# A change to a kernel

A Trainium2 kernel in raw Bass. Each change is traced through the code before it is run; then its result is given, and at the end why.

## The inputs

From the reference program:

~~~python
D_MODEL = 1024
BATCH = 1
SEQ = 256
DEPTH = 2
MLA_HEADS = 6
MLA_NOPE = 64
MLA_ROPE = 32
MLA_V = 64
MLA_Q_RANK = 256
MLA_KV_RANK = 128
MLA_WIDTH = MLA_HEADS * MLA_V
LRU_WIDTH = 384
LRU_BLOCKS = 6
LRU_BLOCK = LRU_WIDTH // LRU_BLOCKS
LRU_C = 8.0
CONV_WIDTH = 4
CONV_PAD = (1, 2)
SWA_Q_HEADS = 4
SWA_KV_HEADS = 2
SWA_HEAD_DIM = 64
SWA_WINDOW = 128
SWA_WIDTH = SWA_Q_HEADS * SWA_HEAD_DIM
MIX_WIDTH = MLA_WIDTH + LRU_WIDTH + SWA_WIDTH
BLOCK_Q = 128
ROPE_THETA = 10000.0
EPS = 1e-6
NEG_BIG = -1e30
IN_SPLITS = (MLA_Q_RANK, MLA_KV_RANK, MLA_ROPE,
             SWA_WIDTH, SWA_KV_HEADS * SWA_HEAD_DIM, SWA_KV_HEADS * SWA_HEAD_DIM,
             LRU_WIDTH, LRU_WIDTH)
IN_WIDTH = 1696
PEER_HEADS = 8
PEER_NKEYS = 128
PEER_EXPERTS = PEER_NKEYS * PEER_NKEYS
PEER_DKEY = 256
PEER_TOPK = 16
PEER_CHUNK = 128
kernel_name = 'hybrid_mla_rglru_swa_peer_encoder'
~~~

The reference program's inputs, by name, type and shape:

~~~text
x: float32 [1, 256, 1024]
positions: int32 [1, 256]
norm_mix: float32 [2, 1024]
w_in: float32 [2, 1024, 1696]
q_norm: float32 [2, 256]
w_uq: float32 [2, 256, 576]
kv_norm: float32 [2, 128]
w_ukv: float32 [2, 128, 768]
conv_w: float32 [2, 4, 384]
conv_b: float32 [2, 384]
lru_wa: float32 [2, 2, 6, 64, 64]
lru_ba: float32 [2, 2, 6, 64]
lru_wx: float32 [2, 2, 6, 64, 64]
lru_bx: float32 [2, 2, 6, 64]
lru_lambda: float32 [2, 2, 384]
swa_sink: float32 [2, 4]
grp_norm: float32 [2, 1024]
w_out: float32 [2, 1024, 1024]
norm_ffn: float32 [2, 1024]
peer_wq: float32 [2, 1024, 2048]
peer_subkeys: float32 [2, 2, 128, 128]
peer_u: float32 [2, 16384, 1024]
peer_v: float32 [2, 16384, 1024]
norm_final: float32 [1024]
~~~

## The kernel

This version passes the check below. Parts that the changes do not touch are left out, as marked.

~~~python
from contextlib import ExitStack
import numpy as np
import concourse.bass as bass
from concourse import mybir
EPS = 1e-6
NEG_BIG = -1e30
P = 128
D = 1024
DC = D // P
SEQ = 256
NT = SEQ // P
DEPTH = 2
H_MLA, NOPE, ROPE, V_MLA = 6, 64, 32, 64
QK = NOPE + ROPE
Q_RANK, KV_RANK = 256, 128
MLA_W = H_MLA * V_MLA
LRU_W = 384
LC = LRU_W // P
LRU_C = 8.0
HALO = 3
H_SWA, KV_SWA, HD = 4, 2, 64
SWA_W = H_SWA * HD
WINDOW = 128
IN_A = Q_RANK + KV_RANK + ROPE + SWA_W + 2 * KV_SWA * HD
IN_W = IN_A + 2 * LRU_W
SQ0 = Q_RANK + KV_RANK + ROPE
# ... lines 27 to 40 left out
I32 = mybir.dt.int32
# ... lines 42 to 45 left out
ROUND = 1.5 * 2.0 ** 23
TWO_PI_1, TWO_PI_2 = 6.28125, 0.00193500518798828125
TWO_PI_3 = 2 * np.pi - TWO_PI_1 - TWO_PI_2
PI_IN = 3.1415925
C_ID, C_IOTA, C_INV, C_MASK = 0, 128, 256, 304
C_EPS = C_MASK + NT * SEQ
C_W = C_EPS + 1
NF = HD // 2 + ROPE // 2
V_NMIX, V_NFFN, V_QN, V_KVN, V_GRP = 0, 8, 16, 18, 19
V_CW, V_CB, V_BA, V_BX, V_LAM, V_SINK = 27, 39, 42, 48, 54, 60
V_W = 64
def encoder(nc, x_in, pos_in, const_in, vec_in, w_in, w_uq, w_ukv, w_lru, w_out, w_q, sub_k,
            peer_u, peer_v, norm_f, x_spill, gates_dram, out):
    ctx = ExitStack()
    with ctx:
        def sem(name):
            return ctx.enter_context(nc.semaphore(name))
        base_byte = -(-nc.sbuf_base // 32) * 32
        ctx.enter_context(nc.sbuf_tensor("arena", [P, 53200], F32))
        def at(name, word, shape, dt=F32):
            return nc.alloc_sbuf_tensor_at(name, shape, dt, offset=base_byte + 4 * word)
        const = at("const", 0, [P, C_W])
        cos = at("cos", 824, [P, NT, NF])
        sin = at("sin", 920, [P, NT, NF])
        vec = at("vec", 1016, [P, V_W])
        skT = at("skT", 1080, [P, 2, NK])
        stat = at("stat", 1336, [P, 256])
        x = at("x", 1600, [P, NT, D])
        xT = at("xT", 3648, [P, DC, SEQ])
        mixT = at("mixT", 5696, [P, DC, SEQ])
        ARENA_A = 7744
        ARENA_B = ARENA_A + 32768
        win_a = at("win_a", ARENA_A, [P, DC, IN_A])
        win_b = at("win_b", ARENA_A + DC * IN_A, [P, DC, 2 * LRU_W])
        wq = at("wq", ARENA_A, [P, 2 * PH, DC, P])
        wout = at("wout", ARENA_A + 16384, [P, DC, D])
        wuq = at("wuq", ARENA_A + 24576, [P, 2, H_MLA * QK])
        wukv = at("wukv", ARENA_A + 25728, [P, H_MLA * (NOPE + V_MLA)])
        wlru = at("wlru", ARENA_A + 26496, [P, 12, P])
        xs = at("xs", ARENA_A + 28032, [P, NT, D])
        ropeA = at("ropeA", ARENA_A + 28032, [P, 384])
        ropeB = at("ropeB", ARENA_A + 28032 + 384, [P, 384])
        ones = at("ones", ARENA_A + 32384, [P, P])
        qb = at("qb", ARENA_A + 30080, [P, NT, H_MLA, QK])
# ... lines 90 to 94 left out
        xc = at("xc", ARENA_A + 784, [P, LC, SEQ])
        lr = at("lr", ARENA_A + 1552, [P, 2, LC, SEQ])
        li = at("li", ARENA_A + 3088, [P, 2, LC, SEQ])
        la = at("la", ARENA_A + 4624, [P, 2, LC, SEQ])
        lt = at("lt", ARENA_A + 6160, [P, 2, LC, SEQ])
        proj = at("proj", ARENA_B, [P, NT, IN_A])
        cT = at("cT", ARENA_B + 1856, [P, 3, SEQ])
        qkT = at("qkT", ARENA_B + 2624, [P, H_MLA, 2 * SEQ])
        vb = at("vb", ARENA_B + 5696, [P, NT, H_MLA, V_MLA])
        sT = at("sT", ARENA_B + 6464, [P, 6, SEQ])
# ... lines 105 to 110 left out
        x_back = at("x_back", ARENA_B, [P, NT, D])
# ... lines 112 to 129 left out
        x_lo = at("x_lo", 3648, [P, DC, SEQ], F32R)
        x_hi = at("x_hi", 5696, [P, DC, SEQ], F32R)
        bank = [ctx.enter_context(nc.psum_tensor(f"bank{b}", [P, 512], F32)) for b in range(8)]
# ... lines 133 to 144 stand in the diff
        s_nf, s_spill, s_back, s_out = sem("ld_nf"), sem("spilled"), sem("x_back"), sem("stored")
        ld_raw = [sem(f"ld_raw{s}") for s in range(RAWS)]
        zeroed, ones_ready = sem("zeroed"), sem("ones_ready")
        ang_ready, trig = sem("ang_ready"), sem("trig")
        x_ready, rms_ready, xs_ready, xT_ps, xT_ready = (
            sem(n) for n in ("x_ready", "rms_ready", "xs_ready", "xT_ps", "xT_ready"))
        proj_ps, proj_a, proj_d, lru_ps, lx_ready, lg_ready = (
            sem(n) for n in ("proj_ps", "proj_a", "proj_d", "lru_ps", "lx_ready", "lg_ready"))
        c_rms, cn_ready, cT_ps, cT_ready, q_ps, kv_ps, q_nope, q_rope, kv_a, k_rope, s_rope = (
# ... lines 154 to 167 stand in the diff
        xhi_ready, xlo_ready, one_eq, one_j_ready, one_i_ready, gate_ps, gate_ready = (
            sem(n) for n in ("xhi_ready", "xlo_ready", "one_eq", "one_j_ready", "one_i_ready", "gate_ps", "gate_ready"))
        hi_done, lo_done, blk_done, gelu_done, pf_done, p_hi, p_lo = (
            sem(n) for n in ("hi_done", "lo_done", "blk_done", "gelu_done", "pf_done", "p_hi", "p_lo"))
# ... lines 172 to 176 left out
        GB = GT // 2
        U_LOW = (HK - NG) // 4
        TURNS = HK // 4
        def lru_bank(j):
# ... lines 181 to 192 stand in the diff
                if lay == 0:
                    sp.dma_start(vec[:], vec_in[lay]).then_inc(s_vec, 16)
                    for c in range(DC):
                        sp.dma_start(win_a[:, c], w_in[lay, :, c * IN_A:(c + 1) * IN_A]).then_inc(s_win_a, 16)
                    sp.dma_start(win_b[:], w_in[lay, :, DC * IN_A:]).then_inc(s_win_b, 16)
                else:
                    sp.wait_ge(p_lo, halves(lay, 0) * HK // 2)
                sp.dma_start(wuq[:], w_uq[lay]).then_inc(s_wuq, 16)
                sp.dma_start(wukv[:], w_ukv[lay]).then_inc(s_wukv, 16)
                sp.wait_ge(zeroed, lay + 1)
                sp.dma_start(wlru[0:64, :, 0:64], w_lru[lay, 0:64]).then_inc(s_lru, 16)
                sp.dma_start(wlru[64:P, :, 64:P], w_lru[lay, 64:P]).then_inc(s_lru, 16)
                sp.dma_start(wout[:], w_out[lay]).then_inc(s_wout, 16)
                sp.dma_start(skT[:], sub_k[lay]).then_inc(s_sk, 16)
# ... lines 207 to 215 stand in the diff
                for half in range(2):
                    for table, run in ((peer_u, 0), (peer_v, HK)):
                        first = 1 if half == 0 and run == 0 else 0
# ... lines 219 to 244 left out
                        elif half and lay + 1 < DEPTH:
# ... lines 246 to 254 left out
                            sp.dma_start(win_b[:], w_in[lay + 1, :, DC * IN_A:]).then_inc(s_win_b, 16)
# ... lines 256 to 260 left out
                sp.dma_start(x_back[:], x_spill).then_inc(s_back, 16)
# ... lines 262 to 264 left out
            sp.dma_start(out, xs[:]).then_inc(s_out, 16)
            sp.wait_ge(s_out, 16)
        @block.tensor
        def _(pe):
# ... lines 269 to 281 stand in the diff
                pe.wait_ge(s_win_a, 16 * DC * (lay + 1))
                pe.wait_ge(xT_ready, 8 * (2 * lay + 1))
                HALF = IN_A // 2
                for n in range(NT):
                    for half in range(2):
                        for c in range(DC):
# ... lines 288 to 290 left out
                pe.wait_ge(s_win_b, 16 * (lay + 1))
# ... lines 292 to 303 left out
                pe.wait_ge(s_wuq, 16 * (lay + 1))
# ... lines 305 to 312 left out
                pe.wait_ge(lg_ready, 3 * (lay + 1))
                pe.wait_ge(s_wukv, 16 * (lay + 1))
                W3 = 3 * (NOPE + V_MLA)
                for n in range(NT):
# ... lines 317 to 322 stand in the diff
                pe.wait_ge(k_rope, 2 * (lay + 1))
                for h in range(H_MLA):
                    if h >= 4:
                        pe.wait_ge(qk_ready, H_MLA * lay + h - 3)
                    for w, src in enumerate((qb, kb)):
                        for n in range(NT):
# ... lines 329 to 351 stand in the diff
                        if h < H_MLA:
                            q_, k_ = qkT[0:QK, h, n * P:(n + 1) * P], qkT[0:QK, h, SEQ:]
                        else:
                            g = h - H_MLA
                            q_, k_ = sT[0:HD, g, n * P:(n + 1) * P], sT[0:HD, H_SWA + g // 2, :]
                        last = mm(bank[h % 2][:, n * SEQ:(n + 1) * SEQ], q_, k_, start=True, stop=True)
                    last.then_inc(sc_ps, 1)
                def transpose_p(h):
                    pe.wait_ge(p_ready, NH * lay + h + 1)
                    if h >= 2:
                        pe.wait_ge(pt_ready, NH * lay + h - 1)
# ... lines 363 to 367 left out
                def weigh_v(h):
                    pe.wait_ge(pt_ready, NH * lay + h + 1)
                    if h >= 2:
                        pe.wait_ge(o_done, NH * lay + h - 1)
                    for n in range(NT):
                        for kt in range(NT):
                            if h < H_MLA:
                                v_ = vb[:, kt, h, :]
                            else:
                                g = (h - H_MLA) // 2
                                v_ = proj[:, kt, SV0 + g * HD:SV0 + (g + 1) * HD]
                            last = mm(bank[6 + h % 2][:, n * HD:(n + 1) * HD],
                                      prT[:, h % 2, (kt * NT + n) * P:(kt * NT + n + 1) * P], v_,
                                      start=kt == 0, stop=kt == NT - 1)
                    last.then_inc(o_ps, 1)
                pe.wait_ge(qk_ready, H_MLA * (lay + 1))
                scores(0)
                for h in range(NH):
                    if h + 1 < NH:
                        scores(h + 1)
# ... lines 388 to 413 stand in the diff
                pe.wait_ge(s_sk, 16 * (lay + 1))
                pe.wait_ge(s_wq1, 16 * (lay + 1))
                def key_scores(i):
# ... lines 417 to 503 left out
                    for s in range(4):
                        v_block(s, V + HK - 4 + s, R + HK // 2 - 2 + s // 2, last_block=half == 1 and s == 3)
        @block.scalar
# ... lines 507 to 517 stand in the diff
                    for c in (2 * b, 2 * b + 1):
# ... lines 519 to 527 stand in the diff
                af(stat[:, 16:22], vec[:, V_LAM:V_LAM + 6], ACT.Abs)
# ... lines 529 to 534 stand in the diff
                    af(proj[:, 0, half * HALF:(half + 1) * HALF], bank[half][:, 0:HALF],
                       ACT.Copy).then_inc(proj_a, 1)
                act.wait_ge(proj_d, 2 * (lay + 1))
                act.drain()
                for w, (c0, c1) in enumerate(((0, Q_RANK), (Q_RANK, KR0))):
                    for n in range(NT):
                        af(xs[:, 0, 0:c1 - c0], proj[:, n, c0:c1], ACT.Square,
                           accum_out=stat[:, 4 + 2 * w + n:5 + 2 * w + n])
                        act.drain()
                af(stat[:, 8:10], stat[:, 4:6], ACT.Sqrt, bias=eps, scale=1.0 / Q_RANK)
                af(stat[:, 10:12], stat[:, 6:8], ACT.Sqrt, bias=eps, scale=1.0 / KV_RANK).then_inc(c_rms, 1)
# ... lines 546 to 550 left out
                for j in range(3):
                    g = V_QN + j if j < 2 else V_KVN
                    af(cT[:, j, :], bank[j // 2][:, (j % 2) * SEQ:(j % 2 + 1) * SEQ], ACT.Copy,
                       scale=vec[:, g:g + 1]).then_inc(cT_ready, 1)
                for n in range(NT):
                    for half in range(2):
                        act.wait_ge(q_ps, 4 * lay + 2 * n + half + 1)
                        b = bank[2 * n + half][:, 0:3 * QK].rearrange("p (h d) -> p h d", h=3)
                        af(qb[:, n, 3 * half:3 * half + 3, 0:NOPE], b[:, :, 0:NOPE], ACT.Copy).then_inc(q_nope, 1)
                for n in range(NT):
                    for half in range(2):
                        act.wait_ge(kv_ps, 4 * lay + 2 * n + half + 1)
# ... lines 563 to 585 stand in the diff
                    if h >= 2:
                        act.wait_ge(pt_ps, NH * lay + h - 1)
                    for n in range(NT):
                        src = bank[h % 2] if h < H_MLA else sw
                        last = af(pr[:, h % 2, n * SEQ:(n + 1) * SEQ], src[:, n * SEQ:(n + 1) * SEQ], ACT.Exp,
                                  bias=stat[:, 84 + 2 * h + n:85 + 2 * h + n],
                                  scale=QK ** -0.5 if h < H_MLA else 1.0,
                                  accum_out=stat[:, 104 + 2 * h + n:105 + 2 * h + n])
                        if h >= H_MLA:
                            g = V_SINK + h - H_MLA
# ... lines 596 to 618 stand in the diff
                    act.wait_ge(ld_raw[s], ld)
                    if type(q) is not int or q > 1:
                        act.wait_ge(blk_done, q - 1)
                    af(hl[s % 2][:, 0], raw[:, s], ACT.Copy).then_inc(hi_done, 1)
# ... lines 623 to 627 left out
                def activate(s, q, i):
                    act.wait_ge(blk_done, q + 1)
                    af(act_g[:, bass.ds(i * SEQ, SEQ)], bank[4 + s % 2][:, 0:SEQ], ACT.Gelu).then_inc(gelu_done, 1)
                def copy_gates(s, g, t0, stored):
                    for b in range(2):
# ... lines 633 to 635 left out
                        src = bank[6 + b][:].rearrange("p (t i) -> p t i", t=GB)
# ... lines 637 to 714 left out
            rms(2 * DEPTH)
        @block.vector
        def _(dve):
# ... lines 718 to 727 stand in the diff
                    dve.wait_ge(xT_ps, 4 * o_ + b + 1)
                    for c in (2 * b, 2 * b + 1):
                        ts(xT[:, c, :], bank[4 + b][:, (c % 2) * SEQ:(c % 2 + 1) * SEQ],
                           vec[:, gain + c:gain + c + 1], None, ALU.mult).then_inc(xT_ready, 1)
            def rotate(out1, out2, src, trig_n, heads, half):
                c0 = 0 if half == HD // 2 else HD // 2
                shape = [P, heads, 2, half]
                a = ropeA[:, 0:heads * 2 * half].rearrange("p (h w d) -> p h w d", h=heads, w=2)
                b = ropeB[:, 0:heads * 2 * half].rearrange("p (h w d) -> p h w d", h=heads, w=2)
                cs, sn = (t[:, trig_n, c0:c0 + half].unsqueeze(1).unsqueeze(1).broadcast_to(shape)
                          for t in (cos, sin))
                tt(a, src, cs, ALU.mult)
                tt(b, src, sn, ALU.mult)
                dve.drain()
                tt(out1, a[:, :, 0], b[:, :, 1], ALU.subtract)
# ... lines 743 to 772 stand in the diff
                u, z, z2, q, s8, n8 = (stat[:, 16 + 6 * k:22 + 6 * k] for k in (0, 3, 4, 5, 1, 2))
                ts(z, u, 2.0, None, ALU.add)
                dve.drain()
                v.reciprocal(z, z)
# ... lines 777 to 782 left out
                for k in range(8, 0, -1):
                    dve.drain()
                    stt(q, q, 1.0 / (2 * k + 1), z2, ALU.add, ALU.mult)
                ts(s8, vec[:, V_LAM:V_LAM + 6], -LRU_C, 0.0, ALU.mult, ALU.max)
                dve.drain()
                stt(q, q, 1.0, z, ALU.add, ALU.mult)
# ... lines 789 to 796 stand in the diff
                    cp(proj[:, 1, half * HALF:(half + 1) * HALF], bank[2 + half][:, 0:HALF]).then_inc(proj_d, 1)
                dve.wait_ge(lru_ps, 6 * (lay + 1))
                v.memset(lxp[:, :, 0:1], 0.0)
                v.memset(lxp[:, :, SEQ + 1:], 0.0)
                for c in range(LC):
                    cp(lxp[:, c, 1:SEQ + 1], lru_bank(c)).then_inc(lx_ready, 1)
# ... lines 803 to 811 left out
                dve.wait_ge(trig, 2)
                for n in range(NT):
                    src = proj[:, n, SQ0:SV0].rearrange("p (h w d) -> p h w d", h=6, w=2)
                    rotate(src[:, :, 0], src[:, :, 1], src, n, 6, HD // 2).then_inc(s_rope, 1)
                for n in range(NT):
                    src = proj[:, n, KR0:KR0 + ROPE].rearrange("p (h w d) -> p h w d", h=1, w=2)
# ... lines 818 to 831 stand in the diff
                        src = lxp[:, c, k:k + SEQ]
                        if k == 0:
                            last = ts(xc[:, c], src, w_, vec[:, V_CB + c:V_CB + c + 1], ALU.mult, ALU.add)
                        else:
                            last = stt(xc[:, c], src, w_, xc[:, c], ALU.mult, ALU.add)
# ... lines 837 to 845 stand in the diff
                    nm = stat[:, 84 + 2 * h:86 + 2 * h]
                    mx = stat[:, 64 + 2 * h:66 + 2 * h]
                    if h < H_MLA:
                        v.reduce_max(mx, bank[h % 2][:].rearrange("p (n k) -> p n k", n=NT), AX.X)
                        dve.drain()
                        ts(nm, mx, -QK ** -0.5, None, ALU.mult).then_inc(negm, 1)
                    else:
                        if h > H_MLA:
                            dve.wait_ge(p_ready, NH * lay + h)
# ... lines 855 to 860 left out
                def copy_pT(h):
# ... lines 862 to 864 left out
                    cp(prT[:, h % 2, :], bank[2 + h % 2][:]).then_inc(pt_ready, 1)
                def norm_o(h):
                    dve.wait_ge(o_ps, NH * lay + h + 1)
                    s_ = stat[:, 104 + 2 * h:106 + 2 * h]
# ... lines 869 to 873 left out
                    for n in range(NT):
                        last = ts(o[:, n, h * HD:(h + 1) * HD], bank[6 + h % 2][:, n * HD:(n + 1) * HD],
                                  stat[:, 104 + 2 * h + n:105 + 2 * h + n], None, ALU.mult)
                    last.then_inc(o_done, 1)
# ... lines 878 to 900 stand in the diff
                    dve.drain()
                    tt(f[0], f[0], lg[:].rearrange("p c t -> p (c t)"), ALU.mult)
                    dve.drain()
                    tt(lt[:, 0].rearrange("p c t -> p (c t)"), f[0], f[0], ALU.mult).then_inc(osq_ready, 1)
                row_max(0)
                for h in range(NH):
                    if h + 1 < NH:
                        row_max(h + 1)
# ... lines 909 to 936 stand in the diff
                for n in range(NT):
# ... lines 938 to 947 stand in the diff
                    dve.wait_ge(hi_done, q + 1)
                    tt(hl[s % 2][:, 1], raw[:, s], hl[s % 2][:, 0], ALU.subtract).then_inc(lo_done, 1)
                def top16(val, idx, src, work):
                    v.max(val[:, 0:8], src)
# ... lines 952 to 1106 left out
                        if s == 1:
                            split_p(1, R + HK // 2 - 1, HK - 2)
                dve.wait_ge(blk_done, q0(lay + 1, 0))
                dve.wait_ge(s_back, 16 * (lay + 1))
# ... lines 1111 to 1119 stand in the diff
            for n in range(NT):
                tt(xs[:, n, :], xs[:, n, :], norm_fb[:], ALU.mult).then_inc(final, 1)
        @block.gpsimd
        def _(pool):
            for lay in range(DEPTH):
                if lay:
# ... lines 1126 to 1131 stand in the diff
                    if i >= 2:
                        pool.wait_ge(top2, PH * lay + i - 1)
                    for a0, a1, nb, c0 in ((0, PA, TOP, 0), (PA, TOP, PB, PA * TOP)):
                        sh = [P, NT, a1 - a0, nb]
# ... lines 1136 to 1150 left out
def kernel(**inputs):
# ... lines 1152 to 1159 left out
    const = np.zeros((P, C_W), np.float32)
# ... lines 1161 to 1168 left out
    vec = np.concatenate(
# ... lines 1170 to 1197 left out
~~~

## The check

Each version is built for the chip and then run in the instruction-level simulator with its race detector on. The run must end, and the outputs must be finite and agree with the reference within bounds. A version can fail by a data race, a semaphore race, a deadlock, NaN or inf, wrong values, a read of memory that it has not written, or a refusal by the build. The simulator fills memory that was never written with NaN and refuses most reads of bytes that still belong to an earlier tile.

## Change 1, to the kernel above

~~~diff
--- before.py
+++ after.py
@@ -133,12 +133,12 @@
         ident = const[:, C_ID:C_ID + P]
         iota = const[:, C_IOTA:C_IOTA + NK]
         eps = const[:, C_EPS:C_EPS + 1]
-        ang = at("ang", ARENA_B, [P, 5, NT, NF])
-        posi = at("posi", ARENA_B + 600, [P, NT], I32)
-        posf = at("posf", ARENA_B + 608, [P, NT])
+        ang = at("ang", ARENA_B + 12096, [P, 5, NT, NF])
+        posi = at("posi", ARENA_B + 12576, [P, NT], I32)
+        posf = at("posf", ARENA_B + 12584, [P, NT])
         norm_fb = at("norm_fb", ARENA_A, [P, D])
-        s_const, s_pos, s_x, s_vec, s_win_a, s_win_b, s_wuq, s_wukv, s_lru, s_wout, s_wq1, s_wq0, s_sk = (
-            sem("ld_" + n) for n in ("const", "pos", "x", "vec", "win_a", "win_b", "wuq", "wukv", "lru",
+        s_const, s_pos, s_x0, s_x1, s_vec, s_win_a, s_win_b, s_wuq, s_wukv, s_lru, s_wout, s_wq1, s_wq0, s_sk = (
+            sem("ld_" + n) for n in ("const", "pos", "x0", "x1", "vec", "win_a", "win_b", "wuq", "wukv", "lru",
                                      "wout", "wq1", "wq0", "sk"))
         final = sem("final")
         gates_out, gates_back = [sem(f"gates_out{s}") for s in range(2)], sem("gates_back")
@@ -154,14 +154,14 @@
             sem(n) for n in ("c_rms", "cn_ready", "cT_ps", "cT_ready", "q_ps", "kv_ps", "q_nope", "q_rope",
                              "kv_a", "k_rope", "s_rope"))
         qk_ps, qk_ready, sT_ps, sT_ready = (sem(n) for n in ("qk_ps", "qk_ready", "sT_ps", "sT_ready"))
-        lam_u, lam_ready, xc_ready, gates_ps, gates_ready, a_ready, t_ready, bq_ready, b_root = (
+        lam_u, lam_ready, xc_ready, gates_ps, gates_ready, a_ready, ix_ready, aix_ready, b_root, b_ready = (
             sem(n) for n in ("lam_u", "lam_ready", "xc_ready", "gates_ps", "gates_ready", "a_ready",
-                             "t_ready", "bq_ready", "b_root"))
+                             "ix_ready", "aix_ready", "b_root", "b_ready"))
         osq_ready, osum_ps, orms = sem("osq_ready"), sem("osum_ps"), sem("orms")
         sc_ps, negm, p_ready, pt_ps, pt_ready, o_ps, o_done = (
             sem(n) for n in ("sc_ps", "negm", "p_ready", "pt_ps", "pt_ready", "o_ps", "o_done"))
-        o_rms, on_ready, oT_ps, mix_a, mix_d, out_ps, x_mid = (
-            sem(n) for n in ("o_rms", "on_ready", "oT_ps", "mix_a", "mix_d", "out_ps", "x_mid"))
+        o_rms, on_ready, oT_ps, mix_a, mix_d, out_ps = (
+            sem(n) for n in ("o_rms", "on_ready", "oT_ps", "mix_a", "mix_d", "out_ps"))
         ph_q, ph_qT, ph_s, top1, cand_ready, top2, ge_in, ge_out, eg_ready, egT_ps, egT_ready = (
             sem(n) for n in ("ph_q", "ph_qT", "ph_s", "top1", "cand_ready", "top2", "ge_in", "ge_out",
                              "eg_ready", "egT_ps", "egT_ready"))
@@ -181,12 +181,14 @@
             c = j % LC
             return bank[4 + 2 * (j // LC) + c // 2][:, (c % 2) * SEQ:(c % 2 + 1) * SEQ]
         def mix_bank(j):
-            b, w = (j // 2, j % 2) if j < 3 else (2, j - 3)
+            b, w = (4 + j // 2, j % 2) if j < 3 else (6, j - 3)
             return bank[b][:, w * SEQ:(w + 1) * SEQ]
+        osum = bank[5][:, SEQ:]
         block = ctx.enter_context(nc.Block())
         @block.sync
         def _(sp):
-            sp.dma_start(x[:], x_in).then_inc(s_x, 16)
+            for n, s_ in enumerate((s_x0, s_x1)):
+                sp.dma_start(x[:, n], x_in[:, n]).then_inc(s_, 16)
             sp.dma_start(const[:], const_in).then_inc(s_const, 16)
             sp.dma_start(posi[:], pos_in).then_inc(s_pos, 16)
             for lay in range(DEPTH):
@@ -207,9 +209,9 @@
                 sp.wait_ge(lru_ps, 6 * (lay + 1))
                 sp.wait_ge(proj_ps, 4 * (lay + 1))
                 sp.dma_start(wq[:, PH:], w_q[lay, :, PH:]).then_inc(s_wq1, 16)
-                sp.wait_ge(mix_d, 5 * (lay + 1))
+                sp.wait_ge(mix_d, 5 * lay + 3)
                 sp.dma_start(wq[:, 0:PH], w_q[lay, :, 0:PH]).then_inc(s_wq0, 16)
-                sp.wait_ge(x_mid, 4 * (lay + 1))
+                sp.wait_ge(x_ready, 4 * lay + 2)
                 sp.dma_start(x_spill, x[:]).then_inc(s_spill, 16)
                 for s in range(RAWS):
                     sp.dma_start(raw[:, s], peer_u[lay, s]).then_inc(ld_raw[s], 16)
@@ -269,13 +271,13 @@
             mm = nc.tensor.matmul
             tr = nc.tensor.transpose
             def transpose_x(o_):
-                pe.wait_ge(xs_ready, 2 * (o_ + 1))
-                for c in range(DC):
-                    b, w = bank[4 + c // 2], (c % 2) * SEQ
-                    for n in range(NT):
+                for n in range(NT):
+                    pe.wait_ge(xs_ready, 2 * o_ + n + 1)
+                    for c in range(DC):
+                        b, w = bank[4 + c // 2], (c % 2) * SEQ
                         last = tr(b[:, w + n * P:w + (n + 1) * P], xs[:, n, c * P:(c + 1) * P], ident)
-                    if c % 2:
-                        last.then_inc(xT_ps, 1)
+                        if c % 2 and n:
+                            last.then_inc(xT_ps, 1)
             pe.wait_ge(s_const, 16)
             for lay in range(DEPTH):
                 transpose_x(2 * lay)
@@ -317,6 +319,15 @@
                     for half in range(2):
                         mm(bank[4 + 2 * n + half][:, 0:W3], cT[:, 2, n * P:(n + 1) * P],
                            wukv[:, half * W3:(half + 1) * W3], start=True, stop=True).then_inc(kv_ps, 1)
+                pe.wait_ge(xc_ready, lay + 1)
+                pe.wait_ge(s_lru, 32 * (lay + 1))
+                for g in range(12):
+                    if g % 2 == 0 and g < 8:
+                        pe.wait_ge(kv_a, 4 * lay + g // 2 + 1)
+                    elif g % 2 == 0:
+                        pe.wait_ge(gates_ready, 12 * lay + g - 6)
+                    mm(bank[4 + (g // 2) % 4][:, (g % 2) * SEQ:(g % 2 + 1) * SEQ], wlru[:, g, :],
+                       xc[:, g % LC, :], start=True, stop=True).then_inc(gates_ps, 1)
                 pe.wait_ge(q_nope, 4 * (lay + 1))
                 pe.wait_ge(q_rope, 4 * (lay + 1))
                 pe.wait_ge(kv_a, 4 * (lay + 1))
@@ -329,23 +340,21 @@
                             last = tr(bank[h % 4][0:QK, w * SEQ + n * P:w * SEQ + (n + 1) * P],
                                       src[:, n, h, :], ident)
                     last.then_inc(qk_ps, 1)
-                pe.wait_ge(s_rope, 2 * (lay + 1))
-                for j in range(H_SWA + KV_SWA):
-                    for n in range(NT):
-                        last = tr(bank[4 + j // 2][0:HD, (j % 2) * SEQ + n * P:(j % 2) * SEQ + (n + 1) * P],
-                                  proj[:, n, SQ0 + j * HD:SQ0 + (j + 1) * HD], ident)
-                    if j % 2:
-                        last.then_inc(sT_ps, 1)
-                pe.wait_ge(xc_ready, lay + 1)
-                pe.wait_ge(s_lru, 32 * (lay + 1))
-                pe.wait_ge(sT_ready, 3 * (lay + 1))
-                for g in range(12):
-                    if g >= 4:
-                        pe.wait_ge(gates_ready, 12 * lay + 2 * (g // 2) - 2)
-                    mm(bank[4 + (g // 2) % 2][:, (g % 2) * SEQ:(g % 2 + 1) * SEQ], wlru[:, g, :],
-                       xc[:, g % LC, :], start=True, stop=True).then_inc(gates_ps, 1)
+                def windowed_T(k):
+                    if k == 0:
+                        pe.wait_ge(s_rope, 2 * (lay + 1))
+                        pe.wait_ge(gates_ready, 12 * (lay + 1))
+                    if k == 2:
+                        pe.wait_ge(sT_ready, 3 * lay + 1)
+                    for j in (2 * k, 2 * k + 1):
+                        for n in range(NT):
+                            last = tr(bank[4 + k % 2][0:HD, (j % 2) * SEQ + n * P:(j % 2) * SEQ + (n + 1) * P],
+                                      proj[:, n, SQ0 + j * HD:SQ0 + (j + 1) * HD], ident)
+                    last.then_inc(sT_ps, 1)
                 NH = H_MLA + H_SWA
                 def scores(h):
+                    if h == H_MLA:
+                        pe.wait_ge(sT_ready, 3 * (lay + 1))
                     if h >= 2:
                         pe.wait_ge(p_ready, NH * lay + h - 1)
                     for n in range(NT):
@@ -388,26 +397,42 @@
                     transpose_p(h)
                     if h:
                         weigh_v(h - 1)
-                weigh_v(NH - 1)
+                    if 1 <= h < 4:
+                        windowed_T(h - 1)
                 pe.wait_ge(ones_ready, lay + 1)
                 pe.wait_ge(osq_ready, lay + 1)
                 for c in range(LC):
-                    last = mm(bank[4][:, 0:SEQ], ones[:], lt[:, 0, c, :], start=c == 0, stop=c == LC - 1)
+                    last = mm(osum, ones[:], lt[:, 0, c, :], start=c == 0, stop=c == LC - 1)
                 last.then_inc(osum_ps, 1)
-                pe.wait_ge(on_ready, 2 * (lay + 1))
-                for j in range(5):
+                def mixed_T(blocks):
+                    for j in blocks:
+                        for n in range(NT):
+                            last = tr(mix_bank(j)[:, n * P:(n + 1) * P],
+                                      o[:, n, j * P:(j + 1) * P], ident)
+                    last.then_inc(oT_ps, 1)
+                pe.wait_ge(on_ready, 2 * lay + 1)
+                mixed_T((0, 1, 2))
+                weigh_v(NH - 1)
+                def out_chunk(n, half, c):
+                    return mm(bank[2 * n + half][:], mixT[:, c, n * P:(n + 1) * P],
+                              wout[:, c, half * 512:(half + 1) * 512], start=c == 0, stop=c == DC - 1)
+                pe.wait_ge(s_wout, 16 * (lay + 1))
+                for c in range(6):
+                    if c < 3:
+                        pe.wait_ge(mix_a, 3 * lay + c + 1)
+                    else:
+                        pe.wait_ge(mix_d, 5 * lay + c - 2)
                     for n in range(NT):
-                        last = tr(mix_bank(j)[:, n * P:(n + 1) * P],
-                                  o[:, n, j * P:(j + 1) * P], ident)
-                last.then_inc(oT_ps, 1)
+                        for half in range(2):
+                            out_chunk(n, half, c)
+                    if c == 3:
+                        pe.wait_ge(on_ready, 2 * (lay + 1))
+                        mixed_T((3, 4))
                 pe.wait_ge(mix_d, 5 * (lay + 1))
-                pe.wait_ge(mix_a, 3 * (lay + 1))
-                pe.wait_ge(s_wout, 16 * (lay + 1))
                 for n in range(NT):
                     for half in range(2):
-                        for c in range(DC):
-                            last = mm(bank[4 + 2 * n + half][:], mixT[:, c, n * P:(n + 1) * P],
-                                      wout[:, c, half * 512:(half + 1) * 512], start=c == 0, stop=c == DC - 1)
+                        for c in (6, 7):
+                            last = out_chunk(n, half, c)
                         last.then_inc(out_ps, 1)
                 transpose_x(2 * lay + 1)
                 pe.wait_ge(xT_ready, 8 * (2 * lay + 2))
@@ -507,11 +532,15 @@
         def _(act):
             af = nc.scalar.activation
             def rms(o_):
-                act.wait_ge(x_ready, 4 * (o_ + 1))
-                for n in range(NT):
+                for n in range(NT):
+                    if o_:
+                        act.wait_ge(x_ready, 2 * (o_ - 1) + n + 1)
+                    else:
+                        act.wait_ge((s_x0, s_x1)[n], 16)
                     af(xs[:, n, :], x[:, n, :], ACT.Square, accum_out=stat[:, n:n + 1])
-                act.drain()
-                af(stat[:, 2:4], stat[:, 0:2], ACT.Sqrt, bias=eps, scale=1.0 / D).then_inc(rms_ready, 1)
+                    act.drain()
+                    af(stat[:, 2 + n:3 + n], stat[:, n:n + 1], ACT.Sqrt, bias=eps,
+                       scale=1.0 / D).then_inc(rms_ready, 1)
             def copy_xT(o_, gain):
                 for b in (0, 2):
                     act.wait_ge(xT_ps, 4 * o_ + b + 1)
@@ -519,9 +548,6 @@
                         af(xT[:, c, :], bank[4 + b][:, (c % 2) * SEQ:(c % 2 + 1) * SEQ], ACT.Copy,
                            scale=vec[:, gain + c:gain + c + 1]).then_inc(xT_ready, 1)
             act.wait_ge(s_const, 16)
-            act.wait_ge(ang_ready, 1)
-            af(sin[:], ang[:, 1], ACT.Sin).then_inc(trig, 1)
-            af(cos[:], ang[:, 2], ACT.Sin).then_inc(trig, 1)
             for lay in range(DEPTH):
                 rms(2 * lay)
                 act.wait_ge(s_vec, 16 * (lay + 1))
@@ -529,6 +555,10 @@
                 act.drain()
                 af(stat[:, 16:22], stat[:, 16:22], ACT.Exp, scale=-1.0).then_inc(lam_u, 1)
                 copy_xT(2 * lay, V_NMIX)
+                if lay == 0:
+                    act.wait_ge(ang_ready, 1)
+                    af(sin[:], ang[:, 1], ACT.Sin).then_inc(trig, 1)
+                    af(cos[:], ang[:, 2], ACT.Sin).then_inc(trig, 1)
                 HALF = IN_A // 2
                 for half in range(2):
                     act.wait_ge(proj_ps, 4 * lay + half + 1)
@@ -563,23 +593,23 @@
                         b = bank[4 + 2 * n + half][:, 0:3 * (NOPE + V_MLA)].rearrange("p (h d) -> p h d", h=3)
                         af(kb[:, n, 3 * half:3 * half + 3, 0:NOPE], b[:, :, 0:NOPE], ACT.Copy)
                         af(vb[:, n, 3 * half:3 * half + 3, :], b[:, :, NOPE:], ACT.Copy).then_inc(kv_a, 1)
-                for h in range(H_MLA):
-                    act.wait_ge(qk_ps, H_MLA * lay + h + 1)
-                    af(qkT[0:QK, h, :], bank[h % 4][0:QK, :], ACT.Copy).then_inc(qk_ready, 1)
                 for g in range(12):
                     d, kind, c = g // 6, (g // 3) % 2, g % 3
                     act.wait_ge(gates_ps, 12 * lay + 2 * (g // 2) + 2)
                     v0 = (V_BX if kind else V_BA) + 3 * d + c
-                    af((li if kind else lr)[:, d, c, :], bank[4 + (g // 2) % 2][:, (g % 2) * SEQ:(g % 2 + 1) * SEQ],
+                    af((li if kind else lr)[:, d, c, :], bank[4 + (g // 2) % 4][:, (g % 2) * SEQ:(g % 2 + 1) * SEQ],
                        ACT.Sigmoid, bias=vec[:, v0:v0 + 1]).then_inc(gates_ready, 1)
-                act.drain()
+                for h in range(H_MLA):
+                    act.wait_ge(qk_ps, H_MLA * lay + h + 1)
+                    af(qkT[0:QK, h, :], bank[h % 4][0:QK, :], ACT.Copy).then_inc(qk_ready, 1)
                 act.wait_ge(lam_ready, lay + 1)
-                for g in range(6):
-                    last = af(la[:, g // 3, g % 3, :], lr[:, g // 3, g % 3, :], ACT.Exp, scale=stat[:, 28 + g:29 + g])
-                last.then_inc(a_ready, 1)
-                for g in range(6):
-                    last = af(lr[:, g // 3, g % 3, :], lr[:, g // 3, g % 3, :], ACT.Tanh, scale=stat[:, 22 + g:23 + g])
-                last.then_inc(t_ready, 1)
+                def square_o(w, c0, c1):
+                    for n in range(NT):
+                        af(xs[:, 0, 0:c1 - c0], o[:, n, c0:c1], ACT.Square,
+                           accum_out=stat[:, 164 + 2 * w + n:165 + 2 * w + n])
+                        act.drain()
+                    af(stat[:, 168 + 2 * w:170 + 2 * w], stat[:, 164 + 2 * w:166 + 2 * w], ACT.Sqrt, bias=eps,
+                       scale=1.0 / (c1 - c0)).then_inc(o_rms, 1)
                 NH = H_MLA + H_SWA
                 for h in range(NH):
                     act.wait_ge(negm, NH * lay + h + 1)
@@ -596,23 +626,24 @@
                             last = af(stat[:, 124 + 2 * h + n:125 + 2 * h + n], vec[:, g:g + 1], ACT.Exp,
                                       bias=stat[:, 84 + 2 * h + n:85 + 2 * h + n])
                     last.then_inc(p_ready, 1)
+                    if h < 6:
+                        af(la[:, h // 3, h % 3, :], lr[:, h // 3, h % 3, :], ACT.Exp,
+                           scale=stat[:, 28 + h:29 + h]).then_inc(a_ready, 1)
+                        af(lr[:, h // 3, h % 3, :], lr[:, h // 3, h % 3, :], ACT.Tanh, scale=stat[:, 22 + h:23 + h])
                     if h == 6:
-                        act.wait_ge(bq_ready, lay + 1)
-                        af(lr[:], lr[:], ACT.Sqrt, scale=2.0).then_inc(b_root, 1)
-                act.wait_ge(o_done, NH * (lay + 1))
-                for w, (c0, c1) in enumerate(((0, MLA_W), (MLA_W, MLA_W + SWA_W))):
-                    for n in range(NT):
-                        af(xs[:, 0, 0:c1 - c0], o[:, n, c0:c1], ACT.Square,
-                           accum_out=stat[:, 164 + 2 * w + n:165 + 2 * w + n])
                         act.drain()
-                af(stat[:, 168:170], stat[:, 164:166], ACT.Sqrt, bias=eps, scale=1.0 / MLA_W)
-                af(stat[:, 170:172], stat[:, 166:168], ACT.Sqrt, bias=eps, scale=1.0 / SWA_W).then_inc(o_rms, 1)
+                        af(lr[:], lr[:], ACT.Sqrt).then_inc(b_root, 1)
+                    if h == 8:
+                        act.wait_ge(o_done, NH * lay + H_MLA)
+                        square_o(0, 0, MLA_W)
                 act.wait_ge(osum_ps, lay + 1)
-                af(lt[:, 1, 0, :], bank[4][:, 0:SEQ], ACT.Sqrt, bias=eps, scale=1.0 / LRU_W).then_inc(orms, 1)
-                act.wait_ge(oT_ps, lay + 1)
+                act.wait_ge(oT_ps, 2 * lay + 1)
+                af(lt[:, 1, 0, :], osum, ACT.Sqrt, bias=eps, scale=1.0 / LRU_W).then_inc(orms, 1)
                 for j in range(3):
                     af(mixT[:, j, :], mix_bank(j), ACT.Copy,
                        scale=vec[:, V_GRP + j:V_GRP + j + 1]).then_inc(mix_a, 1)
+                act.wait_ge(o_done, NH * (lay + 1))
+                square_o(1, MLA_W, MLA_W + SWA_W)
                 rms(2 * lay + 1)
                 copy_xT(2 * lay + 1, V_NFFN)
                 def split_hi(s, q, ld):
@@ -718,10 +749,10 @@
             v = nc.vector
             cp, tt, ts, stt = v.tensor_copy, v.tensor_tensor, v.tensor_scalar, v.scalar_tensor_tensor
             def scale_x(o_):
-                dve.wait_ge(rms_ready, o_ + 1)
-                v.reciprocal(stat[:, 2:4], stat[:, 2:4])
-                dve.drain()
-                for n in range(NT):
+                for n in range(NT):
+                    dve.wait_ge(rms_ready, 2 * o_ + n + 1)
+                    v.reciprocal(stat[:, 2 + n:3 + n], stat[:, 2 + n:3 + n])
+                    dve.drain()
                     ts(xs[:, n, :], x[:, n, :], stat[:, 2 + n:3 + n], None, ALU.mult).then_inc(xs_ready, 1)
             def copy_xT(o_, gain):
                 for b in (1, 3):
@@ -743,30 +774,29 @@
                 r = tt(out2, a[:, :, 1], b[:, :, 0], ALU.add)
                 dve.drain()
                 return r
-            dve.wait_ge(s_pos, 16)
-            dve.wait_ge(s_const, 16)
-            cp(posf[:], posi[:])
-            dve.drain()
-            for n in range(NT):
-                ts(ang[:, 0, n], const[:, C_INV:C_INV + NF], posf[:, n:n + 1], None, ALU.mult)
-            dve.drain()
-            for w, quarter in ((1, 0.0), (2, 0.25)):
-                ts(ang[:, 3], ang[:, 0], 1.0 / (2 * np.pi), quarter, ALU.mult, ALU.add)
-                dve.drain()
-                ts(ang[:, 3], ang[:, 3], ROUND, ROUND, ALU.add, ALU.subtract)
-                dve.drain()
-                src = ang[:, 0]
-                for part in (TWO_PI_1, TWO_PI_2, TWO_PI_3):
-                    stt(ang[:, w], ang[:, 3], -part, src, ALU.mult, ALU.add)
-                    src = ang[:, w]
+            def angles():
+                dve.wait_ge(s_pos, 16)
+                dve.wait_ge(s_const, 16)
+                cp(posf[:], posi[:])
+                dve.drain()
+                for n in range(NT):
+                    ts(ang[:, 0, n], const[:, C_INV:C_INV + NF], posf[:, n:n + 1], None, ALU.mult)
+                dve.drain()
+                for w, quarter in ((1, 0.0), (2, 0.25)):
+                    ts(ang[:, 3], ang[:, 0], 1.0 / (2 * np.pi), quarter, ALU.mult, ALU.add)
                     dve.drain()
-                ts(ang[:, w], ang[:, w], quarter * 2 * np.pi, PI_IN, ALU.add, ALU.min)
-                dve.drain()
-                ts(ang[:, w], ang[:, w], -PI_IN, None, ALU.max)
-            dve.drain()
-            cp(ang[:, 4], ang[:, 3]).then_inc(ang_ready, 1)
-            dve.wait_ge(s_x, 16)
-            v.memset(stat[:, 12:13], 0.0).then_inc(x_ready, 4)
+                    ts(ang[:, 3], ang[:, 3], ROUND, ROUND, ALU.add, ALU.subtract)
+                    dve.drain()
+                    src = ang[:, 0]
+                    for part in (TWO_PI_1, TWO_PI_2, TWO_PI_3):
+                        stt(ang[:, w], ang[:, 3], -part, src, ALU.mult, ALU.add)
+                        src = ang[:, w]
+                        dve.drain()
+                    ts(ang[:, w], ang[:, w], quarter * 2 * np.pi, PI_IN, ALU.add, ALU.min)
+                    dve.drain()
+                    ts(ang[:, w], ang[:, w], -PI_IN, None, ALU.max)
+                dve.drain()
+                cp(ang[:, 4], ang[:, 3]).then_inc(ang_ready, 1)
             for lay in range(DEPTH):
                 scale_x(2 * lay)
                 dve.wait_ge(lam_u, lay + 1)
@@ -789,8 +819,11 @@
                 dve.drain()
                 stt(s8, q, 2 * LRU_C, s8, ALU.mult, ALU.add)
                 dve.drain()
-                ts(n8, s8, -1.0, None, ALU.mult).then_inc(lam_ready, 1)
+                ts(n8, s8, -1.0, None, ALU.mult)
+                ts(s8, s8, 0.5, None, ALU.mult).then_inc(lam_ready, 1)
                 copy_xT(2 * lay, V_NMIX)
+                if lay == 0:
+                    angles()
                 HALF = IN_A // 2
                 for half in range(2):
                     dve.wait_ge(proj_ps, 4 * lay + 2 + half + 1)
@@ -818,14 +851,6 @@
                     rotate(src[:, :, 0], src[:, :, 1], src, n, 1, ROPE // 2)
                     cp(kb[:, n, :, NOPE:], proj[:, n, KR0:KR0 + ROPE].unsqueeze(1)
                        .broadcast_to([P, H_MLA, ROPE])).then_inc(k_rope, 1)
-                for n in range(NT):
-                    for half in range(2):
-                        dve.wait_ge(q_nope, 4 * lay + 2 * n + half + 1)
-                        src = (bank[2 * n + half][:, 0:3 * QK].rearrange("p (h d) -> p h d", h=3)[:, :, NOPE:]
-                               .rearrange("p h (w d) -> p h w d", w=2))
-                        dst = qb[:, n, 3 * half:3 * half + 3, NOPE:]
-                        rotate(dst[:, :, 0:ROPE // 2], dst[:, :, ROPE // 2:], src, n, 3,
-                               ROPE // 2).then_inc(q_rope, 1)
                 for k in range(HALO + 1):
                     for c in range(LC):
                         w_ = vec[:, V_CW + LC * k + c:V_CW + LC * k + c + 1]
@@ -837,9 +862,18 @@
                     if k < HALO:
                         dve.drain()
                 last.then_inc(xc_ready, 1)
-                for j in range(3):
-                    dve.wait_ge(sT_ps, 3 * lay + j + 1)
-                    cp(sT[0:HD, 2 * j:2 * j + 2].rearrange("p a t -> p (a t)"), bank[4 + j][0:HD, :]).then_inc(sT_ready, 1)
+                for n in range(NT):
+                    for half in range(2):
+                        dve.wait_ge(q_nope, 4 * lay + 2 * n + half + 1)
+                        src = (bank[2 * n + half][:, 0:3 * QK].rearrange("p (h d) -> p h d", h=3)[:, :, NOPE:]
+                               .rearrange("p h (w d) -> p h w d", w=2))
+                        dst = qb[:, n, 3 * half:3 * half + 3, NOPE:]
+                        rotate(dst[:, :, 0:ROPE // 2], dst[:, :, ROPE // 2:], src, n, 3,
+                               ROPE // 2).then_inc(q_rope, 1)
+                def copy_sT(k):
+                    dve.wait_ge(sT_ps, 3 * lay + k + 1)
+                    cp(sT[0:HD, 2 * k:2 * k + 2].rearrange("p a t -> p (a t)"),
+                       bank[4 + k % 2][0:HD, :]).then_inc(sT_ready, 1)
                 NH = H_MLA + H_SWA
                 def row_max(h):
                     dve.wait_ge(sc_ps, NH * lay + h + 1)
@@ -878,23 +912,18 @@
                 def flat(t):
                     return t[:].rearrange("p d c t -> p (d c t)")
                 def lru_gain():
-                    dve.wait_ge(t_ready, lay + 1)
-                    ts(flat(lt), flat(lr), 1.0, None, ALU.add)
-                    dve.drain()
-                    v.reciprocal(flat(lt), flat(lt))
-                    dve.drain()
-                    tt(flat(lr), flat(lr), flat(lt), ALU.mult).then_inc(bq_ready, 1)
-                    tt(li[:].rearrange("p d c t -> p d (c t)"), li[:].rearrange("p d c t -> p d (c t)"),
-                       xc[:].rearrange("p c t -> p (c t)").unsqueeze(1).broadcast_to([P, 2, LC * SEQ]), ALU.mult)
-                def lru_scan():
-                    dve.wait_ge(b_root, lay + 1)
-                    dve.wait_ge(a_ready, lay + 1)
-                    tt(flat(li), flat(li), flat(lr), ALU.mult)
-                    dve.drain()
+                    dve.wait_ge(a_ready, 6 * (lay + 1))
+                    dve.wait_ge(ix_ready, lay + 1)
+                    stt(flat(li), flat(la), 1.0, flat(li), ALU.add, ALU.mult).then_inc(aix_ready, 1)
+                def lru_scan(d):
+                    dve.wait_ge(b_ready, lay + 1)
                     for c in range(LC):
-                        v.tensor_tensor_scan(lr[:, 0, c, :], la[:, 0, c, :], li[:, 0, c, :], 0.0, ALU.mult, ALU.add)
-                        v.tensor_tensor_scan(lr[:, 1, c, ::-1], la[:, 1, c, ::-1], li[:, 1, c, ::-1], 0.0,
-                                             ALU.mult, ALU.add)
+                        if d == 0:
+                            v.tensor_tensor_scan(lr[:, 0, c, :], la[:, 0, c, :], li[:, 0, c, :], 0.0,
+                                                 ALU.mult, ALU.add)
+                        else:
+                            v.tensor_tensor_scan(lr[:, 1, c, ::-1], la[:, 1, c, ::-1], li[:, 1, c, ::-1], 0.0,
+                                                 ALU.mult, ALU.add)
                 def lru_out():
                     f = [lr[:, d].rearrange("p c t -> p (c t)") for d in range(2)]
                     tt(f[0], f[0], f[1], ALU.add)
@@ -909,28 +938,34 @@
                     copy_pT(h)
                     if h:
                         norm_o(h - 1)
-                    if h == 3:
+                    if 1 <= h < 4:
+                        copy_sT(h - 1)
+                    if h == 6:
                         lru_gain()
                     if h == 7:
-                        lru_scan()
+                        lru_scan(0)
+                    if h == 8:
+                        lru_scan(1)
+                        dve.drain()
+                        lru_out()
+                def scale_o(w, c0, c1):
+                    dve.wait_ge(o_rms, 2 * lay + w + 1)
+                    r_ = stat[:, 168 + 2 * w:170 + 2 * w]
+                    v.reciprocal(r_, r_)
+                    dve.drain()
+                    for n in range(NT):
+                        last = ts(o[:, n, c0:c1], o[:, n, c0:c1], r_[:, n:n + 1], None, ALU.mult)
+                    last.then_inc(on_ready, 1)
+                scale_o(0, 0, MLA_W)
                 norm_o(NH - 1)
-                lru_out()
-                dve.wait_ge(lg_ready, 3 * (lay + 1))
-                dve.wait_ge(o_rms, lay + 1)
-                v.reciprocal(stat[:, 168:172], stat[:, 168:172])
-                dve.drain()
-                for w, (c0, c1) in enumerate(((0, MLA_W), (MLA_W, MLA_W + SWA_W))):
-                    for n in range(NT):
-                        last = ts(o[:, n, c0:c1], o[:, n, c0:c1], stat[:, 168 + 2 * w + n:169 + 2 * w + n], None,
-                                  ALU.mult)
-                    last.then_inc(on_ready, 1)
                 dve.wait_ge(orms, lay + 1)
                 v.reciprocal(lt[:, 1, 0, :], lt[:, 1, 0, :])
                 dve.drain()
                 for c in range(LC):
                     stt(mixT[:, 3 + c, :], lr[:, 0, c, :], vec[:, V_GRP + 3 + c:V_GRP + 4 + c], lt[:, 1, 0, :],
                         ALU.mult, ALU.mult).then_inc(mix_d, 1)
-                dve.wait_ge(oT_ps, lay + 1)
+                scale_o(1, MLA_W, MLA_W + SWA_W)
+                dve.wait_ge(oT_ps, 2 * (lay + 1))
                 for j in (3, 4):
                     ts(mixT[:, 3 + j, :], mix_bank(j),
                        vec[:, V_GRP + 3 + j:V_GRP + 4 + j], None, ALU.mult).then_inc(mix_d, 1)
@@ -938,10 +973,8 @@
                     for half in range(2):
                         dve.wait_ge(out_ps, 4 * lay + 2 * n + half + 1)
                         w = x[:, n, half * 512:(half + 1) * 512]
-                        r = tt(w, w, bank[4 + 2 * n + half][:], ALU.add)
-                        r.then_inc(x_mid, 1)
-                dve.drain()
-                v.memset(stat[:, 12:13], 0.0).then_inc(x_ready, 4)
+                        last = tt(w, w, bank[2 * n + half][:], ALU.add)
+                    last.then_inc(x_ready, 1)
                 scale_x(2 * lay + 1)
                 copy_xT(2 * lay + 1, V_NFFN)
                 def split_lo(s, q):
@@ -1111,9 +1144,8 @@
                 for n in range(NT):
                     for half in range(2):
                         w = slice(half * 512, (half + 1) * 512)
-                        tt(x[:, n, w], x_back[:, n, w], bank[2 * n + half][:], ALU.add)
-                dve.drain()
-                v.memset(stat[:, 12:13], 0.0).then_inc(x_ready, 4)
+                        last = tt(x[:, n, w], x_back[:, n, w], bank[2 * n + half][:], ALU.add)
+                    last.then_inc(x_ready, 1)
             scale_x(2 * DEPTH)
             dve.wait_ge(s_nf, 16)
             dve.drain()
@@ -1126,6 +1158,15 @@
                     pool.wait_ge(p_lo, halves(lay, 0) * HK // 2)
                 nc.gpsimd.memset(wlru[:], 0.0).then_inc(zeroed, 1)
                 nc.gpsimd.memset(ones[:], 1.0).then_inc(ones_ready, 1)
+                pool.wait_ge(gates_ready, 12 * (lay + 1))
+                two = li[:].rearrange("p d c t -> p d (c t)")
+                nc.gpsimd.tensor_tensor(two, two, xc[:].rearrange("p c t -> p (c t)").unsqueeze(1)
+                                        .broadcast_to([P, 2, LC * SEQ]), ALU.mult).then_inc(ix_ready, 1)
+                pool.wait_ge(aix_ready, lay + 1)
+                pool.wait_ge(b_root, lay + 1)
+                nc.gpsimd.tensor_tensor(li[:].rearrange("p d c t -> p (d c t)"),
+                                        li[:].rearrange("p d c t -> p (d c t)"),
+                                        lr[:].rearrange("p d c t -> p (d c t)"), ALU.mult).then_inc(b_ready, 1)
                 for i in range(PH):
                     h = (i + PH // 2) % PH
                     pool.wait_ge(top1, 16 * lay + 2 * i + 2)
~~~

### Trace

1. Hunks in order.
- `ang`, `posi`, `posf` move to ARENA_B+12096, +12576, +12584; `s_x` splits into `s_x0`, `s_x1`.
- New semaphores `ix_ready`, `aix_ready`, `b_ready`; `t_ready`, `bq_ready`, `x_mid` go.
- `mix_bank` moves to banks 4, 4, 5, 6, 6; `osum` is `bank[5][:, SEQ:]`; x loads per n.
- SP: `wq[:, 0:PH]` waits on `mix_d` 5·lay+3; the spill waits on `x_ready` 4·lay+2.
- PE: `transpose_x` n-outer; gate matmuls earlier, banks 4–7; `windowed_T` inside the head loop; output projection in banks 0–3, interleaved.
- ACT: `rms` per n; Sin later; sigmoids before `qkT` copies; Exp/Tanh per head; `square_o`.
- DVE: `scale_x` per n; `angles()` later; `s8` halved; conv before q rope; `copy_sT`; LRU steps split; `scale_o`; `x_ready` per n.
- Pool: two new `tensor_tensor` on `li`.

2. Placement. `ang` holds 5·2·48 = 480 words, 12096 to 12576; `posf` ends at 12586. ARENA_B = 40512, so the end is 53098 < 53200. Tenants of that range are in lines left out.

3. `x_ready`. Two increments per x update, two updates per layer. `rms(1)` waits 1, 2; `rms(2)` 3, 4; `rms(4)` 7, 8. The spill at 2 and 6 follows the mid-layer update. The increment rides on the half=1 add; the Trainium skill (PSUM — Partial Sum Buffer) states the DVE queue is strict FIFO. `scale_x` reads x behind `rms_ready`, which ACT raises after its `x_ready` or `s_x0/s_x1` wait, so the dropped `dve.wait_ge(s_x, 16)` is covered. In `rms`, Square for n=1 writes `xs[:, 1]` while DVE writes `xs[:, 0]`: disjoint.

4. `transpose_x`: `xT_ps` rises only at n=1, c odd: four per call, bank 4+b complete at count b+1. Readers match.

5. Gate banks. g=0,2,4,6 wait `kv_a` 1..4, one per bank 4..7 in the kv copy order. g=8 (bank 4) waits `gates_ready` 2, g=10 (bank 5) waits 4. ACT for g waits `gates_ps` 2·(g//2)+2, after both writes of the bank. `lr` (ARENA_A+1552) and `li` are written inside `win_a`, long after `proj_ps`; `li` ends at 4624, and `win_b` starts at 7424. `lt` (6160–7696) enters `win_b`, written only after `lru_ps`.

6. Any cycle early? PE gates need `xc_ready`; DVE conv now precedes q rope and needs no PE gate result. ACT sigmoids need `gates_ps`; `qkT` copies need `qk_ps`, which needs `q_rope`, fed by `q_nope`, issued earlier on ACT. No cycle.

7. `windowed_T`. k=0 bank 4 and k=1 bank 5 follow `gates_ready` 12; k=2 reuses bank 4 after `sT_ready` 1. `scores(6)` waits `sT_ready` 3, raised at DVE h=3. `osum` in bank 5 comes after that wait. `mixed_T((0,1,2))` writes banks 4 and 5; ACT reads `osum` only after `oT_ps` 2·lay+1, so no PE write overlaps. The osum group has ended before the transpose clears the bank's bits.

8. LRU chain for deadlock. DVE h=6: `lru_gain` needs `a_ready` 6 (ACT h≤5) and `ix_ready`. DVE h=7: `b_ready` needs `b_root`, ACT after h=6, needing `negm` 7 and `pt_ps` 5. ACT h=8 waits `o_done` 6, raised at DVE h=6. ACT h=9 needs `negm` 10, issued at DVE h=8 before the scan. `scale_o(0)` waits `o_rms` 1 from ACT h=8. PE: `osq_ready`, `on_ready` 1, `mixed_T`, then `weigh_v(9)`, which `norm_o(9)` awaits after `scale_o(0)`. `mix_d` 1..3 needs `orms`; c=3 then waits `on_ready` 2, from `scale_o(1)`, needing `square_o(1)`, after `o_done` 10. All resolve.

9. LRU ordering. The `act.drain()` after the sigmoids is removed. Exp at h reads `lr` written by sigmoids; between lie the `qkT` copies and `act.wait_ge(negm, ...)`. That wait traces to `sc_ps`, `qk_ready` 6, raised by ACT copies issued after every sigmoid, so it closes through FIFO completion. Tanh overwrites `lr[h]` right after Exp reads it: same-engine write-after-read, with no wait or drain between the two. Sqrt on `lr[:]` has `act.drain()` before it. Pool's second op waits `aix_ready` and `b_root`; the scan overwrites `lr` after `b_ready`. `lru_scan(1)` then `dve.drain()` precede `lru_out`. The removed `dve.wait_ge(lg_ready, ...)` stood after the `lg` read; PE's `lg_ready` wait orders it transitively. Pool operands are SBUF only.

10. Values. Let s = `lr` times `s8` before halving, with `lr` as the sigmoids left it, a = exp(−s). Old gain: sqrt(2t/(1+t)), t = tanh(s), equals sqrt(1−a²). New: (1+a)·sqrt(tanh(s/2)); tanh(s/2) = (1−a)/(1+a), so the product is sqrt((1−a)(1+a)). Equal. `n8` is computed before the halving overwrites `s8`, and `lam_ready` rides on the later op.

11. `square_o(0)` scratch. It writes `xs[:, 0, 0:384]` = ARENA_A+28032..28416, which is `ropeA`; the last rotate precedes `q_rope`, hence `qk_ps`. It reads `o[:, n, 0:384]` after `o_done` 6.

12. Output banks 0–3. Does PE overwrite a bank still being read? c=0 waits `mix_a` 1, after ACT's last Exp on banks 0, 1. For h≥6 DVE reads the score bank before `negm`; `p_ready` 10 covers it. Banks 2, 3 are read by `copy_pT`; `weigh_v(9)` waits `pt_ready` 10. `mixed_T((3,4))` writes bank 6 after `on_ready` 2, which follows `norm_o(8)`. Each group owns its bank, and bank 6's transposes clear no bits in banks 0–3. `transpose_x` into banks 4–6 follows `xs_ready`, after ACT's `mix_a` copies and DVE's `mix_d` 5.

13. The `wq[:, 0:PH]` load, ARENA_A+0..8192, covers `xc`, `lr`, `li`, `la`, `lt`. It now waits `mix_d` 5·lay+3. The third stt is the last reader of `lr[:, 0]` and `lt[:, 1, 0]`; PE's read of `lt[:, 0]` precedes `osum_ps`, `orms`; Pool's reads precede `b_ready`. The remaining two `mix_d` ops touch bank 6 and `mixT`. At lay=1 the value 8 follows five from layer 0, all on DVE. Closed by that count.

14. Angles. `posi` is loaded at the start and read after `s_pos`. `eps` in `rms(0)` follows `act.wait_ge(s_const, 16)`. ACT waits `ang_ready` after its `copy_xT`; DVE's `copy_xT` precedes `angles()` and needs only PE. The last w=1 max into `ang[:, 1]` is drained later. `dve.wait_ge(trig, 2)` guards `rotate`. `proj` no longer shares bytes with `ang`.

15. `copy_sT` writes `sT` (ARENA_B+6464..8000), apart from `vb` and `qkT`. `scores(6)` reading `sT` and `weigh_v` reading `proj` values keep their waits.

16. Weighing. No deadlock, count mismatch or bank overlap appears, and the gain identity holds. The riskiest new accesses are the early `wq[:, 0:PH]` load, closed by `sp.wait_ge(mix_d, 5 * lay + 3)`, and the undrained Exp/Tanh pair on `lr`, whose reads of the sigmoids' writes are closed by the `negm` chain. Residual risk lies in tenants of lines left out. The forecast is a pass.

Verdict before the run: it passes the check (chance of passing: 66 in 100).

### Result

The version passed the check.

## Why change 1 passed

A near version failed with a data race:

~~~text
PsumBankConflict: PSUM bank conflict (core 0): Activation READ(bank5) and the earlier PE WRITE(bank5) both use PSUM bank 5, partitions 0-31, and nothing orders them: the earlier instruction is PE instruction #267 and engine Activation is only synchronized with PE instructions through #261.
Prior Instruction I-1286 :  PE Matmult out=[dt.float32@bank5_set+128:[[512, 128], [1, 128]]] in=[dt.float32@const_49_set:[[817, 128], [1, 128]], dt.float32@o_85_set+896:[[1280, 128], [1, 128]]] start_tensor_calc=True stop_tensor_calc=True is_transpose=True tile_size=(128, 128) tile_position=(0, 0)  update:S[oT_ps]++1
[cut]
~~~

From that version to this one:

~~~diff
--- before.py
+++ after.py
@@ -638,6 +638,6 @@
                         square_o(0, 0, MLA_W)
                 act.wait_ge(osum_ps, lay + 1)
+                act.wait_ge(oT_ps, 2 * lay + 1)
                 af(lt[:, 1, 0, :], osum, ACT.Sqrt, bias=eps, scale=1.0 / LRU_W).then_inc(orms, 1)
-                act.wait_ge(oT_ps, 2 * lay + 1)
                 for j in range(3):
                     af(mixT[:, j, :], mix_bank(j), ACT.Copy,
~~~

The change puts two tenants in PSUM bank 5: `osum = bank[5][:, SEQ:]` and `mix_bank(2)`, which is `bank[5][:, 0:SEQ]` (b = 4 + 2//2, w = 0). PE writes `osum`, raises `osum_ps`, waits `on_ready`, then `mixed_T((0, 1, 2))` transposes into banks 4, 4, 5 and raises `oT_ps` on the last transpose. The columns are disjoint, but the Trainium skill (PSUM — Partial Sum Buffer) states that two engines on one bank and quadrant collide whatever the addresses, so guards go by bank.

The line that keeps it right is `act.wait_ge(oT_ps, 2 * lay + 1)` standing before `af(lt[:, 1, 0, :], osum, ACT.Sqrt, ...)`. Each layer raises `oT_ps` twice, so 1 and 3 mark the end of the first group; matmuls complete in program order.

In the near version that wait came after the Sqrt, which then had only `osum_ps`. The message names I-1286, a transpose into `bank5_set+128` (j=2, n=1) carrying `S[oT_ps]++1`, as PE #267, with ACT synchronized through #261: six instructions, three blocks times two. The message is cut before it names the ACT instruction, but the `osum` Sqrt is the only instruction that the wait moves across: the `mix_bank(2)` copy follows the `oT_ps` wait in both versions. Before the change the sum sat in bank 4 and the mix transposes in banks 0 to 2, so `osum_ps` sufficed. A chip run: not run.

The trace in hindsight. Step 7 decided it: "ACT reads `osum` only after `oT_ps` 2·lay+1" is exactly the line the near version lacked, although step 16 ranked two other accesses as riskiest. One detail in step 12 is not shown: "For h≥6 DVE reads the score bank before `negm`" rests on left-out lines of `row_max` and is a guess rather than a shown fact; no printed number contradicts it. Step 12 also gives `transpose_x` banks 4–6, but `bank[4 + c // 2]` runs over banks 4 to 7; bank 7 is last read by `norm_o(NH - 1)`, which stands earlier on DVE than the `xs_ready` that those transposes wait on. Step 2 and step 9's use of `lg_ready` also rested on left-out lines. The pass settles, for the simulator, the tenants of the `ang` range, the undrained Exp/Tanh pair on `lr`, and the early `wq[:, 0:PH]` load.

To carry over. When a change moves two PSUM results into one bank, even at disjoint columns, check that each ACT or DVE read waits, directly or through a chain of waits, for the last PE write that can be in flight in that bank, not only for its own producer.
